# A change to a kernel

A Trainium2 kernel in raw Bass. Each change is traced through the code before it is run; then its result is given, and at the end why.

## The inputs

From the reference program:

~~~python
D_MODEL = 2048
BATCH = 1
SEQ = 256
DEPTH = 1
GRID_W = 64
CTX_LEN = 256
HA = 8
DK_A = 128
DV_A = 128
WK_A = HA * DK_A
WA = HA * DV_A
CHUNK_A = 64
POOL_WINDOWS = (2, 4, 8, 16)
N_POOL = 4
POOL_GW = 256
WB = N_POOL * POOL_GW
HQ = 8
HKV = 2
GQ = HQ // HKV
HD = 128
WC = HQ * HD
WINDOW = 128
BLOCK_Q = 128
ROPE_THETA = 10000.0
N_BRANCH = 3
BRANCH_W = 1024
D_FF = 4 * D_MODEL
N_ADA = 6
LN_EPS = 1e-5
RMS_EPS = 1e-6
ALPHA = (2.0 * DEPTH) ** 0.25
BETA = (8.0 * DEPTH) ** -0.25
COL_AQ = 0
COL_AI = COL_AQ + WK_A
COL_AG = COL_AI + WA
COL_AFF = COL_AG + WA
COL_AFB = COL_AFF + WK_A
COL_B = COL_AFB + WK_A
COL_CQ = COL_B + WB
COL_CK = COL_CQ + WC
COL_CV = COL_CK + HKV * HD
COL_GATE = COL_CV + HKV * HD
N_COLS = COL_GATE + N_BRANCH * D_MODEL
kernel_name = 'hybrid_dit_hgrn2_pool_swa_trunk'
_drawn_inputs = setup_inputs
def setup_inputs(seed: int = 0) -> dict:
    key = jax.random.key(seed)
    ks = jax.random.split(key, 20)
    def nrm(k, shape, s):
        return jax.random.normal(k, shape, jnp.float32) * s
    return {
        'x': nrm(ks[0], (BATCH, SEQ, D_MODEL), 1.0),
        'c': nrm(ks[1], (BATCH, D_MODEL), 1.0),
        'ctx': nrm(ks[2], (BATCH, CTX_LEN, D_MODEL), 1.0),
        'c_ctx': nrm(ks[3], (D_MODEL,), 1.0),
        'w_ada': nrm(ks[4], (DEPTH, D_MODEL, N_ADA * D_MODEL), 0.3 * D_MODEL ** -0.5),
        'b_ada': nrm(ks[5], (DEPTH, N_ADA * D_MODEL), 0.02),
        'w_in': nrm(ks[6], (DEPTH, D_MODEL, N_COLS), D_MODEL ** -0.5),
        'hgrn_lb': nrm(ks[7], (DEPTH, 2, WK_A), 0.1),
        'hgrn_norm': 1.0 + nrm(ks[8], (DEPTH, WA), 0.1),
        'pool_w': nrm(ks[9], (DEPTH, N_POOL, POOL_GW, POOL_GW), POOL_GW ** -0.5),
        'pool_scale': 1.0 + nrm(ks[10], (DEPTH, WB), 0.1),
        'attn_sink': nrm(ks[11], (DEPTH, HQ), 0.5),
        'w_branch': nrm(ks[12], (DEPTH, N_BRANCH, BRANCH_W, D_MODEL), BRANCH_W ** -0.5),
        'w_out': nrm(ks[13], (DEPTH, D_MODEL, D_MODEL), BETA * D_MODEL ** -0.5),
        'ln1_g': 1.0 + nrm(ks[14], (DEPTH, D_MODEL), 0.1),
        'ln1_b': nrm(ks[15], (DEPTH, D_MODEL), 0.02),
        'w_ff1': nrm(ks[16], (DEPTH, D_MODEL, D_FF), D_MODEL ** -0.5),
        'w_ff2': nrm(ks[17], (DEPTH, D_FF, D_MODEL), BETA * D_FF ** -0.5),
        'ln2_g': 1.0 + nrm(ks[18], (DEPTH, D_MODEL), 0.1),
        'ln2_b': nrm(ks[19], (DEPTH, D_MODEL), 0.02),
    }
def setup_inputs(seed=0):
    import zlib
    import numpy as np
    out = dict(_drawn_inputs(seed))
    spreads = {}
    factors = {'ctx': 8.0,
     'c_ctx': 8.0,
     'b_ada': 3.76,
     'hgrn_norm': 23.758,
     'pool_scale': 8.0,
     'attn_sink': 8.0,
     'ln1_b': 2.745,
     'ln2_b': 2.931}
    for name, (base, spread) in spreads.items():
        noise = np.random.default_rng([zlib.crc32(name.encode()), seed]).standard_normal(out[name].shape)
        drawn = base * np.exp(spread * noise) if base else spread * noise
        out[name] = jnp.asarray(drawn.astype(out[name].dtype))
    for name, factor in factors.items():
        out[name] = (out[name] * factor).astype(out[name].dtype)
    return out
~~~

## The kernel

This version passes the check below. Parts that the changes do not touch are left out, as marked.

~~~python
from contextlib import ExitStack
import numpy as np
import concourse.bass as bass
from concourse import mybir
F32 = mybir.dt.float32
F32R = mybir.dt.float32r
U8 = mybir.dt.uint8
ALU = mybir.AluOpType
ACT = mybir.ActivationFunctionType
AX = mybir.AxisListType.X
P = 128
D = 2048
T = 256
C = 256
KT = D // P
PW = 512
CK = 4
HEADS = 8
# ... lines 19 to 39 left out
class Stream:
# ... lines 41 to 43 left out
        self.split_order, self.halves = [], {}
        self.ring = RAW + EXTRA
        self.slots, self.uses, self.holder = [], [], []
    def add(self, kind, name, n, src, index, halves=2):
        self.place[name, n] = at = len(self.order)
        slot = at % self.ring
        before = [m for m in range(at) if self.slots[m] == slot]
        self.slots.append(slot)
        self.uses.append(len(before) + 1)
        self.holder.append(before[-1] if before else None)
        self.nth[name, n] = self.count[kind]
        self.count[kind] += 1
        self.order.append((kind, name, n, src, index))
        if kind == "s":
            self.split_order.append((name, n))
            first = sum(count for _, count in self.halves.values())
            self.halves[name, n] = (first, halves)
# ... lines 61 to 68 left out
    def split(self, name, n):
        return sum(self.halves[name, n])
# ... lines 71 to 85 left out
    for kt in range(KT):
# ... lines 87 to 90 left out
        if kt in (1, 5, 9, 14):
# ... lines 92 to 113 left out
        for pp in range(4):
# ... lines 115 to 130 left out
ST = stream()
class Panels:
# ... lines 133 to 136 left out
        self.last, self.base, self.before, self.own = {}, {}, {}, {}
    def together(self, banks, order, who):
        for at, (name, n, h) in enumerate(order):
# ... lines 140 to 146 left out
        for name, own in banks.items():
# ... lines 148 to 152 left out
    def add(self, name, first, chunks, banks, who):
        for n in range(first, first + chunks):
            for h in range(2):
                if n == first + chunks - 1 and h == 1:
                    self.base[name, first] = self.blocks
                    self.blocks += len(banks)
                    self.last[ST.half(name, n, h)] = ("blk_done", self.blocks)
                else:
                    self.used += 1
                    self.last[ST.half(name, n, h)] = ("w_used", self.used)
        self.before[name, first] = [self.bank.get(b) for b in banks]
        self.own[name, first] = self.emptied[who]
        for b in banks:
            self.emptied[who] += 1
            self.bank[b] = (who, self.emptied[who])
SIDE = ("side 0", "side 1", "side 2", "side 3")
def panels():
    pn = Panels()
    four = (0, 1, 2, 3)
# ... lines 172 to 177 left out
    pn.together({"vals": four, "keys": ("side 2", "side 3")}, order, "A")
    pn.add("vals", 4, 4, four, "A")
    pn.add("cv", 0, 2, (2, 3), "A")
    for it in range(4):
        pn.add("forget", 4 * it, 4, four, "A")
# ... lines 183 to 190 stand in the diff
            pn.add("gates", 24 * j + 6 * pp + 4, 2, (2, 3), "V")
    for i in range(4):
        pn.add("out", 4 * i, 4, (0, 1) if i % 2 == 0 else (2, 3), "V")
    for f in range(4):
        for i in range(4):
            pn.add("mlp", 32 * f + 4 * i, 4, (four, SIDE)[i % 2], "V")
        for i in range(4):
            pn.add("mlp", 32 * f + 16 + 4 * i, 4, (0, 1) if i % 2 == 0 else (2, 3), "V")
    return pn
PN = panels()
def build(nc, vecs, cst, rcnt, masks, xT, xtok, rows, w_ad1, w_ada, w_in, w_ck, w_cv, pool_w, w_br, w_out, w_f1, w_f2, outT):
    weights_of = {"w_ad1": w_ad1, "w_ada": w_ada, "w_in": w_in, "w_ck": w_ck, "w_cv": w_cv, "w_br": w_br, "w_out": w_out,
                  "w_f1": w_f1, "w_f2": w_f2}
    with ExitStack() as ctx:
        KB = 1024
# ... lines 206 to 208 left out
        def at(name, shape, off, dt=F32):
            return nc.alloc_sbuf_tensor_at(name, shape, dt, offset=base + int(off))
        slots = [at(f"raw{n}", [P, CK, PW], off * KB)
                 for n, off in enumerate((0, 8, 16, 24, 160, 168, 184, 208))]
        whi = at("whi", [P, 4, 2, PW], 32 * KB, F32R)
        wlo = at("wlo", [P, 4, 2, PW], 48 * KB, F32R)
        whi_end = at("whi_end", [P, 4, 2, PW], 128 * KB, F32R)
        wlo_end = at("wlo_end", [P, 4, 2, PW], 144 * KB, F32R)
        HALVES = ST.split(*ST.split_order[-1])
# ... lines 218 to 243 left out
        ya = ctx_half("ya", 8, HEADS)
        cq = ctx_half("cq", 24, HEADS)
        xb = ctx_half("xb", 16, HEADS)
# ... lines 247 to 288 left out
        ks = at("ks", [P, 2, T], 160 * KB)
        pin = at("pin", [P, 2, 272], 168 * KB)
        win = [at("win0", [P, 2, 272], 168 * KB + 2304), at("win1", [P, 2, 272], 168 * KB + 4608)]
        pd = at("pd", [P, HEADS, T], 176 * KB)
# ... lines 293 to 298 stand in the diff
        asum_hi = at("asum_hi", [P, PW], 216 * KB + 4 * K_COS, F32R)
        onesR = at("onesR", [P, P], 216 * KB + 4480, F32R)
        sg = at("sg", [P, 2, PW], 212 * KB)
        sq = at("sq", [P, 4, T], 212 * KB)
# ... lines 303 to 317 left out
        main = ctx.enter_context(nc.psum_tensor("main", [P, 4, 512], F32))
        side = ctx.enter_context(nc.psum_tensor("side", [P, 4, 512], F32))
        ADA_PS = 448
        def sem(name):
            return ctx.enter_context(nc.semaphore(name))
# ... lines 323 to 325 left out
        ended = {"w_used": sem("w_used"), "blk_done": sem("blk_done")}
        w_used, blk_done = ended["w_used"], ended["blk_done"]
        freed = {"A": sem("freed_by_act"), "V": sem("freed_by_dve")}
        (vec_in, mods_in, cst_in, mask_in, pool_ld, ax_ld, g1_ld, ln_ld, g2_ld, stored, silu_sig, silu_in, silu_hi, am_out, am_used,
# ... lines 330 to 342 stand in the diff
        def level_blocks(t, h):
            return t.rearrange("p e (n a h) -> p (e n) a h", a=2, h=h)
        def keys_of(unit):
            return slice(384, 512) if unit % 2 == 0 else slice(256, 384)
        def heads_of(it, b):
            first = (it % 2) * PW + HD * b
            return slice(first, first + HD)
        def cols(n):
            return slice(PW * n, PW * (n + 1))
# ... lines 352 to 359 left out
        def _(sp):
            for n, (kind, name, k, src, index) in enumerate(ST.order):
# ... lines 362 to 365 left out
                if ST.holder[n] is not None:
# ... lines 367 to 369 left out
                    elif was == "s":
                        sp.wait_ge(lo_made, ST.split(old, o))
# ... lines 372 to 384 left out
            for q in (1, 3):
                sp.wait_ge(y_out, q + 1)
                sp.dma_start(outT[0, :, cols(q)], res[:, 0, cols(q)]).then_inc(stored, 16)
            for n, q in enumerate((3, 2)):
                sp.wait_ge(row_out, n + 1)
                sp.dma_start(outT[1, :, cols(q)], res[:, 1, cols(q)]).then_inc(stored, 16)
            sp.wait_ge(y_out, 5)
            sp.dma_start(outT[1, :, cols(0)], res[:, 1, cols(0)]).then_inc(stored, 16)
        @block.scalar
        def _(act):
            A = nc.scalar.activation
            drain = nc.scalar.drain
            def split(name, n, halves=None):
                slot = ST.slot(name, n)
                act.wait_ge(raw_full[slot], ST.full(name, n))
                for h in halves or ST.halves_of(name, n):
                    q = ST.half(name, n, h)
                    if half_before(q):
                        which, count = half_before(q)
                        act.wait_ge(ended[which], count)
                    nc.scalar.copy(half_at(q)[0], slots[slot][:, 2 * h:2 * h + 2]).then_inc(hi_made, 1)
# ... lines 406 to 408 left out
            def blk(name, first, b):
                act.wait_ge(blk_done, PN.base[name, first] + b + 1)
# ... lines 411 to 413 left out
            A(sm[:].rearrange("p v k -> p (v k)"), vv[:, V_C:V_C + 2 * KT], ACT.Sigmoid).then_inc(silu_sig, 1)
            act.wait_ge(silu_in, 1)
            act.wait_ge(cleared, 1)
            nc.scalar.copy(sR[:, :, 0:2], sm[:].rearrange("p v k -> p k v")).then_inc(silu_hi, 1)
            def sums_out(n):
# ... lines 419 to 421 left out
                nc.scalar.copy(am[:, n % 2, 0:256], side[:, 1, 256 * (n % 2):256 * (n % 2) + 256]).then_inc(am_out, 1)
# ... lines 423 to 429 left out
            for kt in range(KT):
                sums_out(kt)
                modulated(kt)
                if kt == 0:
                    act.wait_ge(vals_in, 16)
                    nc.scalar.copy(whi[:, 0], slots[ST.slot("vals", 0)][:, 0:2]).then_inc(hi_made, 1)
# ... lines 436 to 444 left out
            def values_out(t):
                for b in range(4):
                    blk("vals", 4 * t, b)
                    nc.scalar.copy((vc, vl)[b // 2][:, b % 2, PW * t:PW * (t + 1)],
                                   main[:, b]).then_inc(freed["A"], 1)
            split("vals", 4)
            values_out(0)
            for b in range(2):
                blk("keys", 0, b)
                nc.scalar.copy(ak[:, b], side[:, 2 + b]).then_inc(freed["A"], 1)
# ... lines 455 to 459 left out
            for b in range(2):
                blk("cv", 0, b)
                nc.scalar.copy(av[:, 2 * b:2 * b + 2].rearrange("p a n -> p (a n)"),
                               main[:, 2 + b]).then_inc(freed["A"], 1)
            def key_copy(it):
                act.wait_ge(key_tr, it + 1)
                nc.scalar.copy(kcT[:], side[:, 0:2].rearrange("p a b -> p (a b)")).then_inc(key_cp, 1)
            def state_copy(it):
                act.wait_ge(st_ps, it + 1)
                nc.scalar.copy(st[:, 4 * it:4 * it + 4].rearrange("p a b -> p (a b)"), side[:, 2]).then_inc(st_cp, 1)
            def gate_log(it, b):
# ... lines 471 to 476 left out
                A(L[:], L[:], ACT.Ln, bias=1.0).then_inc(z_log, 1)
            def gate_keys(it, b):
                act.wait_ge(z_arg, it * 4 + b + 1)
                A(kctx[:, b], zLs[b % 2][:, 0:C], ACT.Exp).then_inc(key_in, 1)
            act.wait_ge(cleared, 2)
            nc.scalar.preload_act_table_set("natural_log_exp_and_others")
            for it in range(4):
# ... lines 484 to 493 left out
                for b in range(4):
# ... lines 495 to 499 left out
                    nc.scalar.copy(z4[:, b], main[:, b]).then_inc(freed["A"], 1)
            for k in range(8):
# ... lines 502 to 510 left out
                if k == 3:
                    for b in range(4):
                        blk("query", 0, b)
                        nc.scalar.copy(q_t[:, b], main[:, b, 0:T]).then_inc(freed["A"], 1)
# ... lines 515 to 518 left out
            def inverse_rms(i):
                nc.scalar.preload_act_table_set("natural_log_exp_and_others")
                act.wait_ge(o_ms, i + 1)
                A(o_r[i], side[:, 0:2].rearrange("p a (c b) -> p (a c) b", b=T), ACT.Ln, scale=4.0 / HD,
                  bias=4.0 * RMS_EPS)
                drain()
                A(o_r[i], o_r[i], ACT.Exp, scale=-0.5).then_inc(o_rs, 1)
                nc.scalar.preload_act_table_set("exp_and_others")
            def level_scores(i, k):
                act.wait_ge(lv_sc, i * 9 + k + 1)
                if i:
                    act.wait_ge(o_ps, i)
                for tile in range(2):
                    half = 1 - tile if LEVELS[k] == 128 else tile
# ... lines 533 to 541 stand in the diff
                nc.scalar.copy(ks[64:128, 0], ak[0:64, h, C:]).then_inc(at_sw, 1)
            nc.scalar.preload_act_table_set("exp_and_others")
            for i in range(2):
                for k in range(12):
# ... lines 546 to 565 stand in the diff
                        A(lv[1][:, 1], lf[:, 4 * i + 8:4 * i + 12], ACT.Exp).then_inc(o_exp, 1)
# ... lines 567 to 572 stand in the diff
                nc.scalar.copy(yR[j % 2][:, :, 0], (ya, xb, cq)[j]).then_inc(y_hi, 1)
            def sum_high(n):
                act.wait_ge(at_rot, 2)
                act.wait_ge(ada_used, n * 4 + 4)
                if n > 8:
                    act.wait_ge(asum_ps, n)
                nc.scalar.copy(asum_hi[:], asum[:]).then_inc(sum_hi, 1)
            def scores_high(h):
                act.wait_ge(at_rot, h + 1)
                nc.scalar.copy(q_hi[:], qr[:])
# ... lines 583 to 588 stand in the diff
            def attended(h, e):
                act.wait_ge(at_o, h * 4 + e + 1)
                nc.scalar.copy(cq[:, h * 4 + e], side[:, 3, 0:T]).then_inc(at_y, 1)
            def attend(h, k):
                u, odd = divmod(k - ATTEND[h] - 2, 2)
                if not odd and 0 <= u < 8:
                    act.wait_ge(at_max, h * 8 + u + 1)
                    c = col[:, u % 2]
                    A(pr[:, u % 2], side[:, u % 2], ACT.Exp, bias=c[:, 2:3], scale=SCALE, accum_out=c[:, 3:4])
                    sink = h * 4 + (V_SINK + u // 2)
                    A(c[:, 4:5], vv[:, sink:sink + 1], ACT.Exp, bias=c[:, 2:3]).then_inc(at_exp, 1)
                u, odd = divmod(k - ATTEND[h] - 4, 2)
                if not odd and 0 <= u < 8:
                    act.wait_ge(at_tr, h * 8 + u + 1)
                    nc.scalar.copy(prT[:, (u // 2) % 2, :, (u % 2) * P:(u % 2 + 1) * P],
# ... lines 604 to 607 left out
            def pools_out():
                for b in range(8):
                    act.wait_ge(pool_ps, b // 2 * 2 + 2 if b < 6 else b + 1)
                    A(xb[:, b], side[:, (b % 7) // 2, (b % 7) % 2 * T:(b % 7) % 2 * T + T], ACT.Identity,
                      scale=vv[:, V_PSC + b:V_PSC + b + 1]).then_inc(pool_y, 1)
# ... lines 613 to 641 left out
            def merged_hi(pp):
                act.wait_ge(m_tr, pp + 1)
                src = side[:, 2 * (pp % 2):2 * (pp % 2) + 2].rearrange("p a (c b) -> p (a c) b", b=T)
                nc.scalar.mul(mR[:, 4 * pp:4 * pp + 4, 0], src, 0.5).then_inc(m_hi, 1)
            for pp in range(4):
                for k in range(6):
# ... lines 648 to 654 left out
                    if pp < 2 and k == 4:
                        act.wait_ge(ax_ld, 16)
                        nc.scalar.mul(ax[:, pp], ax[:, pp], ALPHA).then_inc(ax_in, 1)
            nc.scalar.preload_act_table_set("natural_log_exp_and_others")
            for n in range(15):
                split_after("out", n)
                if n == 0:
                    act.wait_ge(blk_done, PN.base["gates", 70] + 2)
# ... lines 663 to 665 left out
            def inverse_std(n, t):
                act.wait_ge(var_in, 2 * n + t + 1)
                A(rs[:, t:t + 1], mv[:, t, 1:2], ACT.Ln, bias=LN_EPS)
                drain()
                A(rs[:, t:t + 1], rs[:, t:t + 1], ACT.Exp, scale=-0.5).then_inc(rs_out, 1)
            inverse_std(0, 0)
            act.wait_ge(nm_out, 1)
# ... lines 673 to 676 left out
            def h2_high(q, own, nth):
                act.wait_ge(h2_tr, nth + 1)
                if q >= 2:
                    act.wait_ge(h2_lo, 2 * q + 2)
# ... lines 681 to 686 left out
                affine(h2[:, 4 * q + 1, 0], 1).then_inc(h2_hi, 1)
# ... lines 688 to 690 left out
                affine(h4[:, q % 2, 3], 3).then_inc(h2_hi, 1)
            def hidden_in(f, i):
                if f or i:
                    act.wait_ge(hid_lo, 4 * f + i)
                for b in range(4):
                    blk("mlp", 32 * f + 4 * i, b)
                    nc.scalar.copy(sq[:, b], (main, side)[i % 2][:, b, 0:T]).then_inc(hid_in, 1)
            def hidden_high(f, i):
                act.wait_ge(hid_pos, 4 * f + i + 1)
                A(hid[:, 4 * i:4 * i + 4, 0], sq[:], ACT.Square).then_inc(hid_hi, 1)
# ... lines 701 to 712 left out
            for f in range(4):
                for n in range(32):
# ... lines 715 to 722 left out
                    if f == 1 and n == 1:
                        act.wait_ge(x1_done, 1)
# ... lines 725 to 727 left out
            act.wait_ge(y_out, 1)
            act.dma_start(outT[0, :, cols(0)], res[:, 0, cols(0)]).then_inc(stored, 16)
            act.wait_ge(y_out, 3)
            act.dma_start(outT[0, :, cols(2)], res[:, 0, cols(2)]).then_inc(stored, 16)
            inverse_std(1, 1)
            for n, q in enumerate((3, 2, 1)):
                act.wait_ge(scaled, n + 1)
                nc.scalar.copy(res[:, 1, cols(q)], side[:, q]).then_inc(row_out, 1)
            act.wait_ge(row_out, 3)
# ... lines 737 to 739 left out
        def _(pool):
            nc.gpsimd.memset(sR[:].rearrange("p k n -> p (k n)"), 0.0).then_inc(cleared, 1)
            pool.wait_ge(mask_in, 16)
            nc.gpsimd.tensor_copy(mk[:], mk_in[:]).then_inc(cleared, 1)
            TT = nc.gpsimd.tensor_tensor
# ... lines 745 to 780 left out
            def rotate(h):
# ... lines 782 to 788 left out
                TT(qr[:], cq[:, 4 * h:4 * h + 4], cos4, ALU.mult)
# ... lines 790 to 795 left out
            def scores_low(h):
                pool.wait_ge(qk_hi, h + 1)
                TT(q_lo[:], qr[:], q_hi[:].bitcast(F32), ALU.subtract)
                TT(k_lo[:, h], ak[:, h], k_hi[:].bitcast(F32), ALU.subtract).then_inc(qk_lo, 1)
            def group_values(h):
                nc.gpsimd.tensor_copy(avg[:], av[:, :, HD * h:HD * (h + 1)]).then_inc(at_v, 1)
# ... lines 802 to 807 stand in the diff
                    drain()
                    pool.wait_ge(freed["V"], PN.own["gates", 24 * j + 6 * pp + 4] + t + 1)
                    rows_m = m_t[:, t, cols(pp)].rearrange("p (a b) -> p a b", b=C)
# ... lines 811 to 813 left out
            for n in range(4):
                x2 = xb[:, 2 * n:2 * n + 2]
                drain()
                nc.gpsimd.tensor_copy(pin[:, :, 8:8 + T], x2)
                src, lo, hi = pin, 0, 272
                for step in range(n + 1):
# ... lines 820 to 822 left out
                    lo, hi = lo + left, hi - right
                    drain()
                    TT(win[step % 2][:, :, lo:hi], src[:, :, lo - left:hi - left], src[:, :, lo + right:hi + right],
# ... lines 826 to 842 left out
            for n in range(16):
                pool.wait_ge(hid_hi, n + 1)
# ... lines 845 to 847 left out
                TT(hid[:, own, 1], sq[:], hid[:, own, 0].bitcast(F32), ALU.subtract).then_inc(hid_lo, 1)
        @block.vector
        def _(dve):
            TT, TS, STT = nc.vector.tensor_tensor, nc.vector.tensor_scalar, nc.vector.scalar_tensor_tensor
            drain = nc.vector.drain
            def split(name, n, halves=None):
                slot = ST.slot(name, n)
                for h in halves or ST.halves_of(name, n):
                    q = ST.half(name, n, h)
                    dve.wait_ge(hi_made, q + 1)
                    TT(half_at(q)[1], slots[slot][:, 2 * h:2 * h + 2], half_at(q)[0].bitcast(F32),
                       ALU.subtract).then_inc(lo_made, 1)
# ... lines 860 to 862 left out
            def blk(name, first, b):
                dve.wait_ge(blk_done, PN.base[name, first] + b + 1)
# ... lines 865 to 877 left out
            def sum_low(n):
                dve.wait_ge(sum_hi, n - 7)
                TT(asum_lo[:], asum[:], asum_hi[:].bitcast(F32), ALU.subtract).then_inc(sum_lo, 1)
# ... lines 881 to 965 left out
            for b in range(4):
                blk("query", 4, b)
                nc.vector.tensor_copy(q_t[:, 4 + b], main[:, b, 0:T]).then_inc(freed["V"], 1)
# ... lines 969 to 975 left out
            def level_scores(i, k):
# ... lines 977 to 980 left out
                    dve.wait_ge(lv_cp, i * 9 + 2)
                for tile in range(2):
                    src = side[:, 2 * (k % 2) + tile].rearrange("p (e t) -> p e t", e=4)
# ... lines 984 to 989 stand in the diff
                drain()
                for e in range(4):
                    last = STT(ya[:, i * 4 + e], o_r[i][:, e], vv[:, i * 4 + (V_NORM + e):i * 4 + (V_NORM + e + 1)],
                               ya[:, i * 4 + e], ALU.mult, ALU.mult)
                last.then_inc(y_done, 1)
            for i in range(2):
                for k in range(12):
                    if 1 <= k < 10:
                        level_operands(i, k - 1)
                    split_after("mix", 12 * i + k)
                    if i == k == 0:
                        dve.wait_ge(asum_ps, 8)
                        dve.wait_ge(cleared, 2)
# ... lines 1003 to 1006 left out
                    if k == 10:
                        dve.wait_ge(o_exp, i + 1)
                        q4 = q_t[:, 4 * i:4 * i + 4]
                        TT(lv[1][:, 0], lv[1][:, 0], q4, ALU.mult)
# ... lines 1011 to 1026 stand in the diff
            nc.vector.tensor_copy(onesR[:], ones[:])
            STT(shift[:], sc2, 1.0, l1b, ALU.add, ALU.mult)
            drain()
            TT(sh2, sh2, shift[:], ALU.add)
            STT(sc2, sc2, 1.0, l1g, ALU.add, ALU.mult)
            def branch_low(j):
                dve.wait_ge(y_hi, j + 1)
                TT(yR[j % 2][:, :, 1], (ya, xb, cq)[j], yR[j % 2][:, :, 0].bitcast(F32),
                   ALU.subtract).then_inc(y_lo, 1)
            def branch_out(j, pp):
                first = 24 * j + 6 * pp + 4
                for t in range(2):
                    dve.wait_ge(freed["A"], PN.own["gates", first - 4] + t + 1)
                    blk("gates", first, t)
                    if j == 0:
                        STT(m_t[:, t, cols(pp)], sg[:, t], 1.0, main[:, 2 + t], ALU.add,
                            ALU.mult).then_inc(freed["V"], 1)
                    else:
# ... lines 1045 to 1047 left out
                        STT(gz[:, 2 * t:2 * t + 2], as_rows(sg[:, t]), 1.0, as_rows(main[:, 2 + t]),
                            ALU.add, ALU.mult).then_inc(freed["V"], 1)
# ... lines 1050 to 1073 left out
                    TS(c[:, 2:3], c[:, 1:2], -1.0, None, ALU.mult).then_inc(at_max, 1)
            for j in range(2):
                for k in range(24):
# ... lines 1077 to 1082 stand in the diff
                        ada_sum(done)
                        done += 1
                    if j and k % 12 == 9:
                        sum_low(8 + k // 12)
# ... lines 1087 to 1091 left out
            def merged_lo(pp):
                dve.wait_ge(m_hi, pp + 1)
                src = side[:, 2 * (pp % 2):2 * (pp % 2) + 2].rearrange("p a (c b) -> p (a c) b", b=T)
                STT(mR[:, 4 * pp:4 * pp + 4, 1], src, 0.5, mR[:, 4 * pp:4 * pp + 4, 0].bitcast(F32),
                    ALU.mult, ALU.subtract).then_inc(m_lo, 1)
# ... lines 1097 to 1112 left out
            def out_rows(i, t):
                blk("out", 4 * i, t)
                out = res[:, t, cols(i)]
                TT(out.rearrange("p (a b) -> p a b", b=C), as_rows(main[:, 2 * (i % 2) + t]), in_rows(g1b, i),
                   ALU.mult).then_inc(freed["V"], 1)
# ... lines 1118 to 1121 left out
                if i == 3:
                    drain()
                    nc.vector.bn_aggr(mv[:, t], stat[:, t].rearrange("p a b -> p (a b)")).then_inc(var_in, 1)
            for n in range(15):
                split_after("out", n)
                if n == 0:
                    merged_lo(3)
                    dve.wait_ge(ax_in, 2)
# ... lines 1130 to 1136 left out
            dve.wait_ge(rs_out, 1)
            TS(nm[:, 0:1], mv[:, 0, 0:1], -1.0, rs[:, 0:1], ALU.mult, ALU.mult).then_inc(nm_out, 1)
            def h2_low(q, own, nth):
                src = side[:, 2 * (q % 2):2 * (q % 2) + 2].rearrange("p a (c b) -> p (a c) b", b=T)
                dve.wait_ge(h2_hi, 2 * nth + 1)
# ... lines 1142 to 1147 left out
                for h in range(2):
                    if h:
                        dve.wait_ge(h2_hi, 2 * nth + 2)
                    two = slice(4 * q + 2 * h, 4 * q + 2 * h + 2)
                    TT(h2[:, two, 1, own], h4[:, q % 2, 2 * h:2 * h + 2, own], h2[:, two, 0, own].bitcast(F32),
                       ALU.subtract).then_inc(h2_lo, 1)
            def hidden_out(f, i):
                for b in range(4):
                    dve.wait_ge(hid_in, 16 * f + 4 * i + b + 1)
                    TT(sq[:, b], sq[:, b], (main, side)[i % 2][:, b, T:2 * T], ALU.add).then_inc(freed["V"], 1)
                drain()
                nc.vector.tensor_scalar_max(sq[:], sq[:], 0.0).then_inc(hid_pos, 1)
            def ff_out(f, i, t):
                blk("mlp", 32 * f + 16 + 4 * i, t)
                src, out = main[:, 2 * (i % 2) + t], acc[:, t, cols(i)]
                if f == 0:
                    nc.vector.tensor_copy(out, src).then_inc(freed["V"], 1)
                elif f < 3:
                    TT(out, out, src, ALU.add).then_inc(freed["V"], 1)
                else:
                    out = res[:, t, cols(i)]
                    TT(out, src, g2b[:, cols(i)], ALU.mult).then_inc(freed["V"], 1)
            def ff_rows(i, t):
# ... lines 1171 to 1175 left out
                if i == 3:
                    drain()
                    nc.vector.bn_aggr(mv[:, t], stat[:, t].rearrange("p a b -> p (a b)")).then_inc(var_in, 1)
            def last_rows(t):
                dve.wait_ge(rs_out, 3)
                for q in range(4):
# ... lines 1182 to 1185 left out
                    STT(out, out, rs[:, t:t + 1], lnb[:, cols(q)], ALU.mult, ALU.add).then_inc(y_out, 1)
            def residual_rows(t, i):
# ... lines 1188 to 1194 left out
                if t == 1 and i == 3:
                    last.then_inc(x1_done, 1)
# ... lines 1197 to 1206 left out
            dve.wait_ge(rs_out, 2)
# ... lines 1208 to 1251 left out
            def centre(q):
                out = res[:, 1, cols(q)]
                return STT(out, out, mv[:, 1, 0:1], lng[:, cols(q)], ALU.subtract, ALU.mult)
            centre(3).then_inc(centred, 1)
            dve.wait_ge(rs_out, 4)
            TS(diag[:], cs[:, K_ID:K_ID + P], rs[:, 1:2], None, ALU.mult).then_inc(diag_made, 1)
            centre(2).then_inc(centred, 1)
            centre(1).then_inc(centred, 1)
# ... lines 1260 to 1262 left out
            STT(out, out, rs[:, 1:2], lnb[:, cols(0)], ALU.mult, ALU.add).then_inc(y_out, 1)
        @block.tensor
        def _(pe):
            mm = nc.tensor.matmul
            def bank(name, first, b):
                need = PN.before[name, first][b]
                if need:
                    pe.wait_ge(freed[need[0]], need[1])
            def half_ready(name, n, h):
                q = ST.half(name, n, h)
                pe.wait_ge(lo_made, q + 1)
                return q % 4
            def three(out, w_hi, w_lo, x_hi, x_lo, start, stop):
# ... lines 1276 to 1281 stand in the diff
                        if ready is not None:
                            ready(n, h)
                        par = half_ready(name, first + n, h)
# ... lines 1285 to 1295 stand in the diff
                            last.then_inc(w_used, 1)
# ... lines 1297 to 1304 stand in the diff
                for b in blocks:
                    if n == 0 and h == 0:
                        bank(name, first, b)
                    for j in range(2):
                        kt = 4 * n + 2 * h + j
                        mm(parts(ps, b)[:, :, TILES[0]], w_hi[:, j, P * b:P * (b + 1)], h2[:, kt, :, TILES[0]],
                           start=kt == 0, stop=False, skip_group_check=True)
            def wide(name, first, ps, ready=None, between=lambda k: None, apart=0):
                for n in range(4):
                    for h in range(2):
# ... lines 1315 to 1317 left out
                        w_hi, w_lo = half_at(ST.half(name, first + n, h))
                        for b in range(4):
                            if n == 0 and h == 0 and not apart:
                                bank(name, first, b)
                            for j in range(2):
                                kt, own = 4 * n + 2 * h + j, slice(P * b, P * (b + 1))
                                if n < apart:
                                    mm(parts(ps, b)[:, :, TILES[1]], w_hi[:, j, own], h2[:, kt, :, TILES[1]],
                                       start=False, stop=False, skip_group_check=True)
                                else:
                                    mm(ps[:, b], w_hi[:, j, own], h2[:, kt].rearrange("p v t -> p (v t)"),
                                       start=kt == 0, stop=kt == 15, skip_group_check=True)
                            for j in range(2):
                                kt, own = 4 * n + 2 * h + j, slice(P * b, P * (b + 1))
# ... lines 1332 to 1338 left out
            def tokens(name, first, chunks, banks, x, ready=None, between=lambda k: None, apart=0, second=None):
                def half(n, h, t):
                    half_ready(name, first + n, h)
                    w_hi, w_lo = half_at(ST.half(name, first + n, h))
# ... lines 1343 to 1407 left out
            def value_unit(kt, b):
# ... lines 1409 to 1411 left out
                par = half_ready("vals", n, h)
# ... lines 1413 to 1420 left out
            def key_unit(kt, b):
                n, j = kt // 4, kt % 4
                par = half_ready("keys", n, 0)
                w_hi, w_lo = (w[:, par].rearrange("p a (c n) -> p (a c) n", c=2) for w in (whi, wlo))
# ... lines 1425 to 1477 left out
            def ada_spread(n):
# ... lines 1479 to 1481 left out
                pe.wait_ge(sum_lo, n - 7)
                mm(side[:, 2], onesR[:], asum_hi[:], start=True, stop=False)
                mm(side[:, 2], onesR[:], asum_lo[:], start=False, stop=True).then_inc(asum_ps, 1)
            for n in range(4, 8):
                for h in range(2):
                    par = half_ready("vals", n, h)
                    for b in range(4):
                        value_block("vals", n % 4, h, b, par, 4 * (n // 4))
                    if h == 0 and n == 6:
                        pe.wait_ge(freed["A"], PN.own["keys", 0] + 2)
                        ada_turn(0)
            for n in range(2):
                for h in range(2):
                    par = half_ready("cv", n, h)
                    w_hi, w_lo = (w[:, par].rearrange("p a (c n) -> p (a c) n", c=2) for w in (whi, wlo))
                    for b in range(2):
                        if n == 0 and h == 0:
                            bank("cv", 0, b)
                        for j in range(4):
                            kt = 8 * n + 4 * h + j
                            x, start, stop = (hC, hL)[b], kt == 0, kt == KT - 1
                            for tile in range(2):
                                out, own = main[:, 2 + b, 256 * tile:256 * (tile + 1)], slice(P * tile, P * (tile + 1))
                                mm(out, x[:, kt, 0, own], w_hi[:, j], start=start and tile == 0, stop=False,
                                   skip_group_check=tile == 1)
                                mm(out, x[:, kt, 0, own], w_lo[:, j], start=False, stop=False,
                                   skip_group_check=tile == 1)
                                last = mm(out, x[:, kt, 1, own], w_hi[:, j], start=False, stop=stop,
                                          skip_group_check=tile == 1)
# ... lines 1511 to 1599 left out
            def attend(h, k):
                u, odd = divmod(k - ATTEND[h], 2)
                if not odd and 0 <= u < 8:
                    if u == 0:
                        pe.wait_ge(qk_lo, h + 1)
# ... lines 1605 to 1613 left out
                    mm(side[:, u % 2], q_lo[:, u // 2, own], k_hi[:], start=False, stop=True).then_inc(at_sc, 1)
# ... lines 1615 to 1655 left out
            def merged(pp):
                pe.wait_ge(m_done, 8 + 2 * pp + 2)
                if pp >= 2:
                    pe.wait_ge(m_lo, pp - 1)
# ... lines 1660 to 1668 left out
                last.then_inc(m_tr, 1)
# ... lines 1670 to 1799 left out
~~~

## The check

Each version is built for the chip and then run in the instruction-level simulator with its race detector on. The run must end, and the outputs must be finite and agree with the reference within bounds. A version can fail by a data race, a semaphore race, a deadlock, NaN or inf, wrong values, a read of memory that it has not written, or a refusal by the build. The simulator fills memory that was never written with NaN and refuses most reads of bytes that still belong to an earlier tile.

## Change 1, to the kernel above

~~~diff
--- before.py
+++ after.py
@@ -183,8 +183,8 @@
     pn.add("query", 0, 4, four, "A")
     pn.add("query", 4, 4, four, "V")
     for i in range(2):
-        for n, who in enumerate("VAV"):
-            pn.add("mix", 12 * i + 4 * n, 4, four, who)
+        for n in range(3):
+            pn.add("mix", 12 * i + 4 * n, 4, four, "A")
     for j in range(3):
         for pp in range(4):
             pn.add("gates", 24 * j + 6 * pp, 4, (0, 1), "A")
@@ -293,6 +293,7 @@
         ax = at("ax", [P, 2, D], 192 * KB)
         o_s = [cq[:, 4:8], lv[1][:, 0]]
         o_r = [xb[:, 4:8], lv[1][:, 1]]
+        zz = at("zz", [P, 4, 2 * T], 208 * KB)
         avg = at("avg", [P, 4, HD], 208 * KB)
         asum = at("asum", [P, PW], 210 * KB)
         asum_lo = at("asum_lo", [P, PW], 210 * KB, F32R)
@@ -330,13 +331,13 @@
          mods_made, h_hi, h_lo, z_log, z_arg, key_in, key_tr, key_cp, st_ps, st_cp, asum_ps, bc_used, lv_arg,
          lv_exp, lv_op, lv_sc, lv_cp, o_exp, o_op, o_ps, o_sq, o_ms, o_rs, y_done, gs_sig, at_sw, at_rot,
          at_v, at_sc, at_max, at_exp, at_norm, at_tr, at_cp, at_o, at_y, y_hi, y_lo, pool_diff, pool_ps, pool_y, m_done,
-         m_tr, m_hi, m_lo, ax_in, var_in, rs_out, nm_out, h2_tr, h2_hi, h2_lo, x1_done, hid_in, hid_pos, hid_hi, hid_lo, y_out, cleared, sum_hi, sum_lo, centred, diag_made, scaled, row_out, vals_in, qk_hi, qk_lo) = (
+         m_tr, m_hi, m_lo, ax_in, var_in, rs_out, nm_out, h2_tr, h2_hi, h2_lo, x1_done, hid_in, hid_pos, hid_hi, hid_lo, y_out, cleared, sum_hi, sum_lo, centred, diag_made, scaled, row_out, vals_in, qk_hi, qk_lo, z_sum, z_used) = (
             sem(x) for x in (
             "vec_in mods_in cst_in mask_in pool_ld ax_ld g1_ld ln_ld g2_ld stored silu_sig silu_in silu_hi am_out am_used "
             "mods_made h_hi h_lo z_log z_arg key_in key_tr key_cp st_ps st_cp asum_ps bc_used lv_arg "
             "lv_exp lv_op lv_sc lv_cp o_exp o_op o_ps o_sq o_ms o_rs y_done gs_sig at_sw at_rot "
             "at_v at_sc at_max at_exp at_norm at_tr at_cp at_o at_y y_hi y_lo pool_diff pool_ps pool_y m_done "
-            "m_tr m_hi m_lo ax_in var_in rs_out nm_out h2_tr h2_hi h2_lo x1_done hid_in hid_pos hid_hi hid_lo y_out cleared sum_hi sum_lo centred diag_made scaled row_out vals_in qk_hi qk_lo").split())
+            "m_tr m_hi m_lo ax_in var_in rs_out nm_out h2_tr h2_hi h2_lo x1_done hid_in hid_pos hid_hi hid_lo y_out cleared sum_hi sum_lo centred diag_made scaled row_out vals_in qk_hi qk_lo z_sum z_used").split())
         n_done = [sem("n_done_first"), sem("n_done_second")]
         def head_blocks(t, g, h):
             return t[:, 4 * g:4 * g + 4].rearrange("p e (n a h) -> p (e n) a h", a=2, h=h)
@@ -533,9 +534,17 @@
                     last = nc.scalar.copy(pT[:, tile, :, half * P:(half + 1) * P],
                                           side[:, 2 * (k % 2) + tile].rearrange("p (e t) -> p e t", e=4))
                 last.then_inc(lv_cp, 1)
+            def panel_out(n):
+                if n:
+                    act.wait_ge(z_used, n)
+                for b in range(4):
+                    blk("mix", 4 * n, b)
+                    last = nc.scalar.copy(zz[:, b], main[:, b])
+                    last.then_inc(freed["A"], 1)
             def swap(h):
                 g4 = cq[:, 4 * h:4 * h + 4]
                 drain()
+                act.wait_ge(z_used, 3 * h + 2)
                 nc.scalar.copy(qs[0:64], g4[64:128])
                 nc.scalar.copy(qs[64:128], g4[0:64])
                 nc.scalar.copy(ks[0:64, 0], ak[64:128, h, C:])
@@ -546,20 +555,17 @@
                     split_after("mix", 12 * i + k)
                     if i and k == 0:
                         inverse_rms(0)
-                    if k == 3:
-                        for b in range(4):
-                            blk("mix", 12 * i, b)
-                            A(ya[:, i * 4 + b], main[:, b, 0:T], ACT.Tanh, scale=0.5).then_inc(gs_sig, 1)
-                    if k == 7:
-                        for b in range(4):
-                            blk("mix", 12 * i + 4, b)
-                            nc.scalar.copy(cq[:, i * 4 + b], main[:, b, 0:T]).then_inc(freed["A"], 1)
                     if k in (2, 3):
                         level_scores(i, k - 2)
                     if k < 9:
                         act.wait_ge(lv_arg, i * 9 + k + 1)
                         t = lv[k % 2][:].rearrange("p a e t -> p (a e t)")
                         A(t, t, ACT.Exp).then_inc(lv_exp, 1)
+                    if k == 5:
+                        act.wait_ge(z_sum, i + 1)
+                        A(ya[:, 4 * i:4 * i + 4], zz[:, :, 0:T], ACT.Tanh, scale=0.5).then_inc(gs_sig, 1)
+                    if k in (3, 7):
+                        panel_out(3 * i + k // 4)
                     if k == 9:
                         act.wait_ge(lv_sc, i * 9 + 8)
                         A(lv[1][:, 0], lf[:, 4 * i:4 * i + 4], ACT.Exp)
@@ -567,6 +573,7 @@
                     if k == 11:
                         act.wait_ge(o_ps, i + 1)
                         A(o_s[i], side[:, 2:4].rearrange("p a (c b) -> p (a c) b", b=T), ACT.Square).then_inc(o_sq, 1)
+                        panel_out(3 * i + 2)
             swap(0)
             def branch_high(j):
                 act.wait_ge(*((y_done, 2), (pool_y, 8), (at_y, 8))[j])
@@ -583,6 +590,8 @@
                 nc.scalar.copy(k_hi[:], ak[:, h]).then_inc(qk_hi, 1)
             def gate_out(j, pp):
                 first = 24 * j + 6 * pp
+                if j == pp == 0:
+                    act.wait_ge(z_used, 6)
                 for t in range(2):
                     blk("gates", first, t)
                     A(sg[:, t], main[:, t], ACT.Tanh, scale=0.5).then_inc(freed["A"], 1)
@@ -802,6 +811,7 @@
             rotate(0)
             scores_low(0)
             pool.wait_ge(o_ps, 2)
+            pool.wait_ge(z_used, 6)
             group_values(0)
             def merge(j, pp):
                 for t in range(2):
@@ -984,6 +994,9 @@
                     dst = pT[:, tile, :, tile * P:(tile + 1) * P]
                     last = nc.vector.copy_predicated(dst, mk[:, k - 2:k - 1].to_broadcast([P, 4, P]), src)
                 last.then_inc(lv_cp, 1)
+            def halves(n, out):
+                dve.wait_ge(freed["A"], PN.own["mix", 4 * n] + 4)
+                return TT(out, zz[:, :, 0:T], zz[:, :, T:2 * T], ALU.add)
             def outputs(i):
                 dve.wait_ge(o_rs, i + 1)
                 TT(o_r[i], o_r[i], side[:, 2:4].rearrange("p a (c b) -> p (a c) b", b=T), ALU.mult)
@@ -1011,16 +1024,16 @@
                         TT(lv[1][:, 1], lv[1][:, 1], q4, ALU.mult).then_inc(o_op, 1)
                     if 4 <= k < 11:
                         level_scores(i, k - 2)
-                    if k == 3:
-                        for b in range(4):
-                            blk("mix", 12 * i, b)
-                            dve.wait_ge(gs_sig, i * 4 + b + 1)
-                            STT(ya[:, i * 4 + b], ya[:, i * 4 + b], 1.0, main[:, b, 0:T], ALU.add,
-                                ALU.mult).then_inc(freed["V"], 1)
-                    if k == 11:
-                        for b in range(4):
-                            blk("mix", 12 * i + 8, b)
-                            nc.vector.tensor_copy(xb[:, i * 4 + b], main[:, b, 0:T]).then_inc(freed["V"], 1)
+                    if k == 4:
+                        halves(3 * i, zz[:, :, 0:T]).then_inc(z_sum, 1)
+                    if k == 6:
+                        dve.wait_ge(gs_sig, i + 1)
+                        out = ya[:, 4 * i:4 * i + 4]
+                        STT(out, out, 1.0, zz[:, :, 0:T], ALU.add, ALU.mult).then_inc(z_used, 1)
+                    if k == 8:
+                        halves(3 * i + 1, cq[:, 4 * i:4 * i + 4]).then_inc(z_used, 1)
+                    if i and k == 0:
+                        halves(2, xb[:, 0:4]).then_inc(z_used, 1)
             l1g, l1b = vv[:, V_L1G:V_L1G + KT], vv[:, V_L1B:V_L1B + KT]
             sh2, sc2 = mods2[:, 0:KT], mods2[:, KT:2 * KT]
             drain()
@@ -1077,6 +1090,7 @@
                     split_after("gates", 24 * j + k)
                     if j == k == 0:
                         outputs(1)
+                        halves(5, xb[:, 4:8]).then_inc(z_used, 1)
                     if k == 1:
                         branch_low(j)
                     if j and k % 6 in (0, 2):
@@ -1276,6 +1290,8 @@
                 mm(out, w_hi, x_hi, start=start, stop=False)
                 mm(out, w_hi, x_lo, start=False, stop=False)
                 return mm(out, w_lo, x_hi, start=False, stop=stop)
+            def parts(ps, b):
+                return ps[:, b].rearrange("p (v t) -> p v t", v=2)
             def features(name, first, x, lo, hi, ready=None, between=lambda k: None, middle=lambda k: None):
                 for n in range(4):
                     for h in range(2):
@@ -1285,11 +1301,21 @@
                         for b in range(4):
                             if n == 0 and h == 0:
                                 bank(name, first, b)
-                            for j in range(2):
-                                kt = 4 * n + 2 * h + j
-                                w_hi, w_lo = (w[:, par, j, P * b:P * (b + 1)] for w in (whi, wlo))
-                                last = three(main[:, b, 0:hi - lo], w_hi, w_lo, x[:, kt, 0, lo:hi], x[:, kt, 1, lo:hi],
-                                             kt == 0, kt == 15)
+                            own = slice(P * b, P * (b + 1))
+                            if name == "mix":
+                                for j in range(2):
+                                    kt = 4 * n + 2 * h + j
+                                    mm(parts(main, b), whi[:, par, j, own], x[:, kt, :, lo:hi],
+                                       start=kt == 0, stop=kt == 15, skip_group_check=True)
+                                for j in range(2):
+                                    kt = 4 * n + 2 * h + j
+                                    last = mm(main[:, b, 0:T], wlo[:, par, j, own], x[:, kt, 0, lo:hi],
+                                              start=False, stop=kt == 15, skip_group_check=True)
+                            else:
+                                for j in range(2):
+                                    kt = 4 * n + 2 * h + j
+                                    last = three(main[:, b, 0:hi - lo], whi[:, par, j, own], wlo[:, par, j, own],
+                                                 x[:, kt, 0, lo:hi], x[:, kt, 1, lo:hi], kt == 0, kt == 15)
                             if n == 3 and h == 1:
                                 last.then_inc(blk_done, 1)
                         if n < 3 or h == 0:
@@ -1297,8 +1323,6 @@
                         if h == 0:
                             middle(n)
                     between(n)
-            def parts(ps, b):
-                return ps[:, b].rearrange("p (v t) -> p v t", v=2)
             def ahead(name, first, ps, n, h, blocks):
                 pe.wait_ge(hi_made, ST.half(name, first + n, h) + 1)
                 w_hi, _ = half_at(ST.half(name, first + n, h))
~~~

### Trace

1. Hunks in order.
 - `panels()`: all six "mix" panels are emptied by "A".
 - SBUF: `zz` [P, 4, 512] F32 is placed at 208 KB.
 - Semaphores: `z_sum` and `z_used` are added.
 - ACT: `panel_out` copies `main` to `zz`. `swap` waits `z_used`. The per-bank Tanh and the `cq` copies are replaced.
 - ACT: `gate_out` waits `z_used` 6. Pool waits it before `group_values(0)`.
 - DVE: `halves` adds the two 256-column parts of `zz`; the results go to `ya`, `cq` and `xb`.
 - PE: "mix" uses a 512-column product plus a 256-column `wlo` product. `parts` moves up.

2. PE arithmetic. The old form was `w_hi x_hi + w_hi x_lo + w_lo x_hi` in columns 0:256. Now `mm(parts(main, b), whi..., x[:, kt, :, lo:hi], start=kt == 0 ...)` puts hi·hi in 0:256 and hi·lo in 256:512, and `wlo` adds lo·hi to 0:256.
 At kt=0 the start clears the bank and the same matmul writes all 512 columns. kt=1 accumulates, then `wlo` for kt 0 and 1 accumulates.
 At n=3, h=1 the wide matmul for kt=15 has stop set and two `wlo` matmuls follow. The Trainium skill's PSUM page says `last_mm` has no effect on the bits, so they still add. `last` is the final `wlo`, so `blk_done` covers the bank; TensorE writes land in issue order by that page.
 The output is 512 fp32, exactly one bank. The operand matches `h2[:, kt, :, TILES[0]]` in form. The call passing `x`, `lo` and `hi` for "mix" is left out, but the old `main[:, b, 0:T]` reads imply width 256. The values are the same sum once the halves are added.

3. Panel accounting. Does every freed count match? `PN.add` records 4 emptyings by "A" per panel; `panel_out` does four `last.then_inc(freed["A"], 1)`. ACT runs n=0,1,2 at k=3,7,11 of i=0 and n=3,4,5 of i=1: `3 * i + k // 4` gives 0, 1, 3, 4, and `3 * i + 2` gives 2, 5. The DVE increments of `freed["V"]` for mix are removed with the "V" entries. PE takes its bank waits from the same tables. `halves` waits `PN.own["mix", 4 * n] + 4`, all four copies. Whether an omitted line names `freed["V"]` with a mix own-count cannot be read. The printed waits agree.

4. `zz` reuse. The `z_used` producers in DVE order are: i=0 k=6 → 1, k=8 → 2; i=1 k=0 → 3, k=6 → 4, k=8 → 5; gates k=0 → 6. ACT waits `z_used` ≥ n before panel n.
 - n=1 needs the STT at k=6, which itself waited on Tanh by `gs_sig`.
 - n=3 needs `halves(2)`.
 - n=5 needs `halves(4)`.
 Each overwrite therefore follows the last read of the previous contents.

5. Gate path within a panel. DVE k=4 sums in place into `zz[:, :, 0:T]` and raises `z_sum`; ACT k=5 waits `z_sum` i+1, writes `ya`, raises `gs_sig` once; DVE k=6 waits `gs_sig` i+1. Does the DVE read-after-write on `zz` lack a fence? It is closed by the round trip: the sum's completion raised `z_sum`, ACT waited for it, and DVE waited for ACT. The old count of four per i is replaced on both printed sides. All operands are SBUF fp32; Tanh is in `exp_and_others`, already loaded for this loop.

6. Overlap of `zz`, 208 to 216 KB, in the printed lines: `avg` 208–210, `asum`/`asum_lo` 210–212, `sg` and `sq` 212–216, raw slot 7 at 208–216.
 - `avg`: Pool waits `z_used` 6 first.
 - `sg`: `gate_out(0, 0)` waits `z_used` 6.
 - `sq`: MLP only, much later.
 - `asum`: the early sums were read by PE. DVE waits `asum_ps` 8 at i=k=0, and ACT reaches `panel_out(0)` only after `lv_arg` 4 and `blk("mix", 0, b)`. The producer of `lv_arg` and the place of the eighth `ada_turn` are left out, so this edge is probable rather than printed. The next `ada_sum` calls sit under `if j and k % 6 in (0, 2)`, after `halves(5)` on the same engine, with the `drain()` calls of DVE's `attend` between.
 - Raw slot 7 shares bytes with the already live `asum`, so it must have been retired before those sums. The ring lines are left out.

7. Destination timing. `cq[:, 4:8]` is also `o_s[0]`: Square is written at i=0 k=11 and read by PE before `o_ms` 1, which ACT awaits in `inverse_rms(0)` at i=1 k=0. DVE writes it at i=1 k=8 after ACT's `panel_out(4)`. Ordered.
 `xb[:, 4:8]` is `o_r[0]`; `halves(5)` writes it after `outputs(1)`, whose `drain()` follows the last read of it in `outputs(0)`. `xb[:, 0:4]` at i=1 k=0 touches neither.
 Readers: `swap(0)` waits 2 and `swap(1)` waits 5, the counts at which the two `cq` halves exist. Does Pool read `xb` early into `pin`? `pool.wait_ge(z_used, 6)` precedes it in Pool order and comes after both `xb` writes. `branch_high` for j=1 waits `pool_y`, later still.

8. Deadlock.
 - ACT k=5 waits DVE k=4, whose `halves` needs only ACT k=3.
 - ACT k=7 waits DVE k=6, which needs ACT k=5.
 - ACT k=11 waits DVE k=8, which needs ACT k=7.
 - DVE i=1 k=0 needs `panel_out(2)`, already before ACT's split of that step.
 - `gate_out` waits `halves(5)`, which needs `panel_out(5)` and `outputs(1)`, hence `o_rs` 2 from an omitted `inverse_rms(1)` call.

9. One new edge remains: `panel_out(2)` stands after `act.wait_ge(o_ps, i + 1)`, so the banks of mix chunk 12 are freed only after PE has issued `o_ps`. Previously DVE freed them without that wait. Is `o_ps` issued before chunk 12? Those PE lines are left out. DVE finishes the last level and `o_op` at k=10, and ACT expects `o_ps` at k=11, which fits the `between` hook after chunk 10. No cycle follows from the printed lines.

10. Weighing. Arithmetic, counts, reuse of `zz`, and the readers of `ya`, `cq` and `xb` all close. The riskiest access is the write of `zz` over `avg`, `asum` and `sg`; the `z_used` 6 waits in `gate_out` and before `group_values(0)` close the late side. The remaining doubts are the unseen place of `o_ps` (a hang) and of the early `asum` reads (a race). The forecast is a pass.

Verdict before the run: it passes the check (chance of passing: 77 in 100).

### Result

The version passed the check. It also gave the right result on a Trainium2 chip.

## Why change 1 passed

A near version failed with a data race:

~~~text
RaceCondition: Single-core race (core 0)
WRITE(avg_120) without proper synchronization with prior op READ(zz_119) which is DVE instruction #547, but this WRITE is only synchronized with DVE instructions through #546.
Prior Instruction I-4594 : DVE TensorTensor wait:S[freed_by_act]>=56 out=[dt.float32@xb_67_set+2048:[[4096, 128], [512, 4], [1, 256]]] in=[dt.float32@zz_119_set:[[2048, 128], [512, 4], [1, 256]], dt.float32@zz_119_set+256:[[2048, 128], [512, 4], [1, 256]]] op=AluOpType.add  update:S[z_used]++1
[cut]
~~~

From that version to this one:

~~~diff
--- before.py
+++ after.py
@@ -591,4 +591,6 @@
             def gate_out(j, pp):
                 first = 24 * j + 6 * pp
+                if j == pp == 0:
+                    act.wait_ge(z_used, 6)
                 for t in range(2):
                     blk("gates", first, t)
@@ -810,4 +812,5 @@
             scores_low(0)
             pool.wait_ge(o_ps, 2)
+            pool.wait_ge(z_used, 6)
             group_values(0)
             def merge(j, pp):
~~~

The place most easily broken is the new buffer `zz = at("zz", [P, 4, 2 * T], 208 * KB)`. It is 8 KB, so it shares bytes with `avg` at 208 KB, `asum` at 210 KB and `sg` at 212 KB. The last read of `zz`, which stands in the gates loop, is DVE's `halves(5, xb[:, 4:8]).then_inc(z_used, 1)`, the sixth `z_used` increment.

The next writer of the low part is Pool's `group_values(0)`. Its older wait, `pool.wait_ge(o_ps, 2)`, counts an event that does not follow that read. `pool.wait_ge(z_used, 6)` does. The near version lacked it: the message names WRITE(avg_120) against READ(zz_119) by DVE instruction #547, an add that waits `freed_by_act` >= 56, writes `xb_67` and increments `z_used`. The write was ordered with DVE only through #546.

`sg` gets the same wait in `gate_out` at `j == pp == 0`. The near version lacked that wait too, but the message as printed shows only the `avg` pair; whether `sg` would race without it is not shown. The rule, from the message, is that a write must be ordered after an earlier read of the same bytes on another engine.

Within the stage, `act.wait_ge(z_used, n)` keeps each panel's copy behind the previous panel's last read.

The trace in hindsight. The forecast was right. Step 6 decided it, naming both `z_used` 6 waits; step 4 closed the reuse between panels.

Step 7 holds as well: the wait precedes the `pin` copies in Pool order, and the sixth increment follows both `xb` writes.

Steps 6, 8 and 9 rested on left-out lines: the early `asum` reads, the retirement of raw slot 7, the `inverse_rms(1)` call and the place of `o_ps`. The simulator pass settles these for the checker: no hang and no race was found. The recorded chip run also gave the right result.

To carry over. When a new buffer is laid over bytes that later stages reuse, list every later tensor in its range and check that each first writer is ordered after the buffer's last read, by a wait on its own engine or, where that engine made the read, by a wait or an explicit drain.
